# A change to a kernel

A Trainium2 kernel in raw Bass. Each change is traced through the code before it is run; then its result is given, and at the end why.

## The inputs

From the reference program:

~~~python
D_MODEL = 1024
BATCH = 1
SEQ = 512
DEPTH = 2
DEC_BATCH = 1
DEC_SEQ = 64
PAST_LEN = 512
F32 = jnp.float32
CHUNK = 64
N_EVEN = (DEPTH + 1) // 2
N_ODD = DEPTH // 2
EPS = 1e-6
A_HEADS = 4
A_DK = D_MODEL // A_HEADS
A_DV = D_MODEL // A_HEADS
A_QK = A_HEADS * A_DK
A_W = A_HEADS * A_DV
B_HEADS = 4
B_DK = D_MODEL // B_HEADS
B_DV = D_MODEL // B_HEADS
B_QK = B_HEADS * B_DK
B_W = B_HEADS * B_DV
ROPE_BASE = 10000.0
C_HEADS = 4
C_DK = D_MODEL // 2 // C_HEADS
C_DV = D_MODEL // C_HEADS
C_QK = C_HEADS * C_DK
C_W = C_HEADS * C_DV
C_RANK = 16
C_TAU = 16.0
D_DK = 128
D_DV = 128
D_HEADS = D_MODEL // D_DK
D_QK = D_HEADS * D_DK
D_W = D_HEADS * D_DV
CONV_W = 4
CONV_CH = 2 * D_QK + D_W
EVEN_IN = 2 * A_QK + 2 * A_W + 2 * B_QK + B_W + A_W + B_W + 2 * A_HEADS
ODD_IN = 2 * C_QK + C_W + C_RANK + 2 * D_QK + D_W + 2 * D_HEADS + C_W + D_W
kernel_name = 'hybrid_stream_mlstm_ret_gla_gdn'
~~~

The reference program's inputs, by name, type and shape:

~~~text
x_prompt: float32 [1, 512, 1024]
x_sample: float32 [1, 64, 1024]
c_prompt: float32 [1, 1024]
c_sample: float32 [1, 1024]
state_mlstm_C: float32 [1, 1, 4, 256, 256]
state_mlstm_n: float32 [1, 1, 4, 256]
state_mlstm_m: float32 [1, 1, 4]
state_ret: float32 [1, 1, 4, 256, 256]
state_gla: float32 [1, 1, 4, 128, 256]
state_gdn: float32 [1, 1, 8, 128, 128]
cache_gdn_conv: float32 [1, 1, 3, 3072]
w_ada: float32 [2, 1024, 3072]
b_ada: float32 [2, 3072]
g_pre: float32 [2, 1024]
g_post: float32 [2, 1024]
w_in_even: float32 [1, 1024, 9224]
b_if_even: float32 [1, 8]
g_head_even: float32 [1, 2048]
w_out_even: float32 [1, 2048, 1024]
w_in_odd: float32 [1, 1024, 7200]
w_a2: float32 [1, 16, 512]
b_a2: float32 [1, 512]
conv_w: float32 [1, 4, 3072]
a_log: float32 [1, 8]
dt_bias: float32 [1, 8]
g_head_odd: float32 [1, 2048]
w_out_odd: float32 [1, 2048, 1024]
~~~

## The kernel

This version passes the check below. Parts that the changes do not touch are left out, as marked.

~~~python
from contextlib import ExitStack
import numpy as np
import concourse.bass as bass
from concourse import mybir
F32 = mybir.dt.float32
F32R = mybir.dt.float32r
U32 = mybir.dt.uint32
ACT = mybir.ActivationFunctionType
ALU = mybir.AluOpType
AX = mybir.AxisListType
P = 128
D = 1024
KT = D // P
SEQ, DEC = 512, 64
TOK = SEQ + DEC
HALF = TOK // 2
PT = SEQ // P
T = PT + 1
EPS = 1e-6
NEG = -1e30
EVEN_H, GLA_H, GDN_H = 4, 4, 8
# ... lines 22 to 26 left out
def cols(t):
    return slice(t * P, t * P + rows(t))
def shape_constants():
# ... lines 30 to 51 left out
    for name, a in parts.items():
# ... lines 53 to 55 left out
class Signal:
    def __init__(self, sem, per, first):
        self.sem, self.per, self.first = sem, per, first
    def done(self, turn, k):
        return self.sem, turn * self.per + (self.first + k + 1)
    def before(self, turn, k):
        return self.sem, turn * self.per + (self.first + k)
class Link:
# ... lines 64 to 69 left out
    def close(self):
        assert self.k == self.step.per, (self.k, self.step.per)
class Phase:
    def __init__(self, nc, M, name, first=0):
        self.nc, self.M, self.name, self.first, self.ctx, self.counters, self.led = nc, M, name, first, ExitStack(), [], 0
    def __enter__(self):
        return self
    def __exit__(self, *exc):
        if exc[0] is None:
            self.M.left = [s.sem for s in self.counters]
        self.ctx.close()
        return False
    def clear_left(self):
        if self.M.left:
            self.nc.clear_and_free_semaphores(self.M.left)
    def clear_done(self, signals):
        self.nc.clear_and_free_semaphores([s.sem for s in signals])
        self.counters = [s for s in self.counters if s not in signals]
    def sb(self, name, shape, dt=F32):
        return self.ctx.enter_context(self.nc.sbuf_tensor(f"{self.name}_{name}", shape, dt))
    def counter(self, name, per=1, lead=0):
        first = self.first * lead
        s = Signal(self.nc.alloc_semaphore(f"{self.name}_{name}"), per, first)
        if first:
            (self.nc.gpsimd, self.nc.scalar, self.nc.vector)[self.led % 3].sem_inc(s.sem, first)
            self.led += 1
        self.counters.append(s)
        return s
    def fresh(self, name, per=1):
        s = Signal(self.nc.alloc_semaphore(f"{self.name}_{name}"), per, 0)
        self.counters.append(s)
        return s
def matmul_chain(pe, out, pairs):
    for n, (a, b) in enumerate(pairs):
        last = pe.matmul(out, a, b, start=(n == 0), stop=(n == len(pairs) - 1))
    return last
def split_matmul(pe, out, w, x, first, last):
    pe.matmul(out, w[0], x[1], start=first, stop=False)
    pe.matmul(out, w[1], x[0], start=False, stop=False)
    return pe.matmul(out, w[0], x[0], start=False, stop=last)
def log_sigmoid(act, dve, x, a, b, out, S, turn=0):
    if dve is not None:
# ... lines 112 to 115 left out
        return dve.scalar_tensor_tensor(out, x, 0.0, a, ALU.min, ALU.subtract)
# ... lines 117 to 121 left out
               "gdn": ("w_in_odd", tuple(2 * D + RANK + i * D for i in range(3)) + (6 * D + RANK + 2 * GDN_H,)),
               "output0": ("w_out_even", (0,)), "output1": ("w_out_odd", (0,))}
QUARTER = D // 4
class FirstLoads:
    def __init__(self, ph, M, IN, phase):
        name, self.at = FIRST_TILES[phase]
        self.w = IN[name][0].rearrange("(k p) n -> p k n", p=P)
        k = self.w.shape[1]
# ... lines 130 to 136 stand in the diff
    def finish(self, sp):
        sp.wait_ge(*self.loaded.done(0, 16 * len(self.at) - 1))
    def act_split(self, act, out, ct):
        act.wait_ge(*self.loaded.done(0, 16 * len(self.at) - 1))
# ... lines 141 to 147 stand in the diff
        sb = ph.sb
        rest = M["negM"][:].rearrange("p h t -> p (h t)")
        self.vec = rest[:, 0:P]
        self.conv_rows = rest[:, P:2 * P]
        self.junk = rest[:, 2 * P:2 * P + D]
        self.tc = rest[:, 2 * P + D:2 * P + D + 16]
        self.wg = rest[:, 1408:1408 + KT * 36].rearrange("p (k c) -> p k c", k=KT)
        region = M.gT[0][:].rearrange("p a t -> p (a t)")
# ... lines 156 to 174 left out
        self.high, self.tmp_ready, self.low, self.pair = f("hT_high", KT), f("hT_value", 2 * KT), f("hT_low", KT), f("hT_pair", 2)
        self.wg_hi, self.wg_lo, self.gates_psum = f("w_gates_high"), f("w_gates_low"), f("gates_psum_first", 2)
        self.first_signals = [s for s in ph.counters if s is not self.rest_loaded]
    def columns(self, b):
        return self.M["ps"][6 + b % 2][:, 8 * b:8 * b + 8].rearrange("p (c m) -> p c m", m=2)
    def sp_first(self, sp):
        M, IN = self.M, self.IN
# ... lines 182 to 192 left out
    def sp_second(self, sp):
        M, IN = self.M, self.IN
# ... lines 195 to 197 left out
    def act(self, act, high_qk):
        M, IN, PS = self.M, self.IN, self.M["ps"]
# ... lines 200 to 229 left out
        for g in range(2):
# ... lines 231 to 239 left out
            for k in range(4 * g, 4 * g + 4):
# ... lines 241 to 243 left out
                last.then_inc(self.high.sem, 1)
# ... lines 245 to 247 left out
    def pool(self, pool):
        M = self.M
# ... lines 250 to 256 left out
            pool.tensor_tensor(self.rs[0:R, t:t + 1], self.ms[0:R, t:t + 1], M.c("half", R), ALU.pow).then_inc(self.rstd.sem, 1)
        pool.wait_ge(*self.high.done(0, KT - 1))
        pool.tensor_copy(M["hT_pair"][:, :, 0:DEC], M["hT_high"][:, :, SEQ:TOK]).then_inc(self.pair.sem, 1)
        pool.wait_ge(*self.low.done(0, KT - 1))
        pool.tensor_copy(M["hT_pair"][:, :, DEC:P], M["hT_low"][:, :, SEQ:TOK]).then_inc(self.pair.sem, 1)
    def pe(self, pe):
        M, PS = self.M, self.M["ps"]
# ... lines 264 to 298 left out
    def pe_projections(self, pe, w, qk_psum):
        M, PS = self.M, self.M["ps"]
# ... lines 301 to 303 left out
        for k in range(KT):
            pe.wait_ge(*self.low.done(0, k))
            first, last = k == 0, k == KT - 1
            for half in range(2):
                to = slice(half * HALF, (half + 1) * HALF)
# ... lines 309 to 311 left out
                if last:
                    g.then_inc(self.gates_psum.sem, 1)
                    q.then_inc(qk_psum.sem, 1)
    def dve(self, dve, low_qk):
        M, PS, vec = self.M, self.M["ps"], self.M["vec"]
# ... lines 317 to 343 left out
        for b in range(4):
# ... lines 345 to 359 left out
            for k in range(4 * (b // 2), 4 * (b // 2) + 4):
# ... lines 361 to 365 left out
                dve.wait_ge(*self.high.done(0, k))
                dve.tensor_tensor(M["hT_low"][:, k, :], tmp, M["hT_high"][:, k, :].bitcast(F32), ALU.subtract).then_inc(self.low.sem, 1)
            if b == 1:
# ... lines 369 to 371 left out
                dve.tensor_tensor(self.wgl[:], self.wg, self.wgh[:].bitcast(F32), ALU.subtract).then_inc(self.wg_lo.sem, 1)
class MemoryGates:
    def __init__(self, ph, M, IN, OUT, front):
        sb, H = ph.sb, EVEN_H
        self.M, self.IN, self.OUT, self.front = M, IN, OUT, front
# ... lines 377 to 389 left out
    def sp_load(self, sp):
        IN, H = self.IN, EVEN_H
# ... lines 392 to 395 left out
        M, H = self.M, EVEN_H
# ... lines 397 to 406 left out
    def act_take(self, act):
        act.wait_ge(*self.loaded.done(0, 47))
        for half in range(2):
            act.wait_ge(*self.front.gates_psum.done(0, half))
            to = slice(half * HALF, (half + 1) * HALF)
# ... lines 412 to 429 left out
    def dve_cumulate(self, dve):
        M, H, step = self.M, EVEN_H, self.step
        dve.wait_ge(*self.S["log"].done(0, 0))
        dve.scalar_tensor_tensor(self.f, self.f, 0.0, self.a, ALU.min, ALU.subtract).then_inc(step.sem, 1)
# ... lines 434 to 438 left out
        dve.tensor_tensor(self.g, self.g, self.b, ALU.subtract).then_inc(step.sem, 1)
    def dve_rows(self, dve):
        M, H, step, mprev = self.M, EVEN_H, self.step, self.mprev
# ... lines 442 to 444 left out
        for t in range(T):
# ... lines 446 to 449 left out
            to = t + 1 if t < PT - 1 else (T if t == PT - 1 else T + 1)
            dve.wait_ge(*step.done(0, 3 + 2 * t))
            dve.tensor_tensor(mprev[:, to:to + 1], self.b[:, end:end + 1], self.a[:, end:end + 1], ALU.add).then_inc(step.sem, 1)
# ... lines 453 to 461 left out
        M, H, PS = self.M, EVEN_H, self.M["ps"]
# ... lines 463 to 471 left out
    def dve_columns(self, dve):
        M, H, bank, col, bro, arg = self.M, EVEN_H, self.M["ps"][5], self.col, self.bro, self.arg
# ... lines 474 to 481 left out
        dve.tensor_tensor(arg[:, 0], bro[:, 0], col[:, 1], ALU.subtract).then_inc(self.args_ready.sem, 1)
        dve.tensor_tensor(arg[:, 1], col[:, 0], bro[:, 1], ALU.subtract).then_inc(self.args_ready.sem, 1)
        dve.tensor_tensor(arg[:, 2], bro[:, 0], bro[:, 1], ALU.subtract).then_inc(self.args_ready.sem, 1)
# ... lines 485 to 489 left out
        M = self.M
# ... lines 491 to 496 left out
        self.M, self.IN, self.kind, self.acc, self.more_free = M, IN, kind, acc, more_free
# ... lines 498 to 519 left out
        M = self.M
# ... lines 521 to 532 left out
        M = self.M
# ... lines 534 to 541 left out
        M = self.M
# ... lines 543 to 551 left out
        M, vec, conv = self.M, self.M["vec"], self.M["conv"]
# ... lines 553 to 574 left out
class DeltaGates:
    def __init__(self, nc, ph, M, IN):
        sb, sig, H = ph.sb, ph.counter, GDN_H
        self.M, self.IN, self.H = M, IN, H
# ... lines 579 to 614 left out
    def dve_decay(self, dve):
        gi = self.gi
        dve.wait_ge(self.log_ready.sem, 1)
        dve.scalar_tensor_tensor(gi[:], gi[:], 0.0, self.ta[:], ALU.min, ALU.subtract).then_inc(self.step.sem, 1)
# ... lines 619 to 622 left out
        M, H, gi, rows_g = self.M, self.H, self.gi, self.grow
# ... lines 624 to 628 left out
        M, H, gi, rows_g = self.M, self.H, self.gi, self.grow
# ... lines 630 to 636 left out
        M, H, bank = self.M, self.H, self.M["ps"][5]
# ... lines 638 to 645 left out
        M, H, bank, col, bro, arg = self.M, self.H, self.M["ps"][5], self.col, self.bro, self.arg
# ... lines 647 to 666 left out
        self.sem = nc.alloc_semaphore(f"{ph.name}_{name}")
        ph.counters.append(self)
def heads(nc, M, IN, OUT, kind):
    H, DV = 4, 256
# ... lines 671 to 673 left out
    CT = 2 * DT
    NA = 2 if kind == "C" else 0
    NP = NA + 2 * CT
    w_in = IN["w_in_odd" if kind == "C" else "w_in_even"][0].rearrange("(k p) n -> p k n", p=P)
    q0, k0, v0 = {"A": (0, D, 2 * D), "B": (4 * D, 5 * D, 6 * D), "C": (0, 512, D)}[kind]
    gates0 = {"A": [3 * D, 7 * D], "B": [8 * D], "C": [5 * D + 32]}[kind]
    S_in = IN[{"A": "state_mlstm_C", "B": "state_ret", "C": "state_gla"}[kind]][0, 0]
    pS = OUT[{"A": "pC", "B": "pret", "C": "pgla"}[kind]][0, 0]
    sS = OUT[{"A": "sC", "B": "sret", "C": "sgla"}[kind]][0, 0]
    g_col = {"A": 32, "B": 40, "C": 48}[kind]
    g_row = {"A": 0, "B": 8, "C": 0}[kind]
    ms_scale = 1.0 / (4 * DV) if kind == "A" else 1.0 / DV
    QS = (P if kind == "C" else DV) ** -0.5
    PS = M["ps"]
    with Phase(nc, M, {"A": "mlstm", "B": "retention", "C": "gla"}[kind], first=1) as ph:
        sb, sig = ph.sb, ph.counter
        def led(name, per=1):
            return ph.counter(name, per, lead=1)
        lead = 0 if kind == "B" else 1
        if kind == "C":
            chain = DeltaGates(nc, ph, M, IN)
        place = M["x"][:].rearrange("p t d -> p (t d)")
        rqk, rv = (place[:, i * 2 * D:(i + 1) * 2 * D].rearrange("p (a k c) -> p a k c", a=2, k=KT) for i in range(2))
        qkh, qkl = M["w_high"], M["w_low"]
# ... lines 698 to 703 left out
        if kind in "AB":
            acc = sb("later_sum", [P, 2, 512]) if kind == "B" else M.gT[0][:].rearrange("p a t -> p (a t)")[
                :, 14 * TOK:14 * TOK + D].rearrange("p (m c) -> p m c", m=2)
            more = sb("later_ring", [P, 2, 512]) if kind == "B" else M.gT[0][:].rearrange("p a t -> p (a t)")[
                :, 12 * TOK:12 * TOK + D].rearrange("p (m c) -> p m c", m=2)
            later = LaterModulation(ph, M, IN, kind, acc, more, front.ada_psum if kind == "A" else None)
        qk = sb("qkT", [P, CT, TOK]) if kind == "B" else M["gT"][:, 8:8 + CT, :]
# ... lines 711 to 721 left out
        if kind == "A":
            E, arg = sb("E", [P, P]), sb("E_arg", [P, P])
            logit_ready, decay_ready = sig("logit_ready", T), sig("decay_ready", T)
        if kind in "BC":
            raw = sb("qkT_raw", [P, CT, TOK]) if kind == "B" else M["gT"][:, 12:12 + CT, :]
        if kind == "B":
            ra, rb = M["negM"][:, 0, :], M["negM"][:, 1, :]
        if kind == "C":
# ... lines 730 to 735 left out
            wal = sig("w_a2_loaded", 16)
            Lg = {n: sig("ls_" + n) for n in ("abs", "exp", "plus", "log")}
            shifted, exps, b_ready = sig("b_shifted"), sig("b_exps", 3), sig("b_ready")
            sc_ready, nS_ready = sig("state_scaled_ready", PT), led("state_new_ready", T)
        first = FirstLoads(ph, M, IN, {"A": "retention", "B": "output0", "C": "gdn"}[kind])
        NC = (NG + DV) // P
        after = {"A": (0, 2, 2, 4, 4, 6), "B": (0, 2, 4, 6), "C": (1, 2, 3, 4)}[kind]
        wql = [sig(f"w_qk_loaded{i}", 16 * CT // 2) for i in range(2)]
        wvl = [sig(f"w_v_loaded{i}", 16 * NC // 2) for i in range(2)]
        qk_high, qk_low, v_high, v_low = sig("w_qk_split_high", CT), sig("w_qk_split_low", CT), sig("w_v_split_high", NC), led("w_v_split_low", NC)
        sl = sig("state_loaded", 32 if kind == "A" else 16)
        p_st, s_st = led("prompt_state_stored", 32 if kind == "A" else 16), led("sample_state_stored", 32 if kind == "A" else 16)
        qk_psum, qk_copied, qk_ready = sig("qk_psum", NP, lead=NP), led("qk_copied", NP), sig("qk_ready")
        filled = sig("filled")
        gates_psum, tanh_done, scores_psum, scores_ready, nums_psum, squared, mean_ready, rstd_ready = (sig(n, T) for n in (
            "gates_psum", "tanh_done", "scores_psum", "scores_ready", "nums_psum", "squared", "mean_ready", "rstd_ready"))
        (gates_used, v_psum, v_copied, kw_ready, intra_copied, state_psum, state_ready, g_ready, gT_psum, gT_copied) = (
            led(n, T) for n in ("gates_used", "v_psum", "v_copied", "kw_ready", "intra_copied", "state_psum", "state_ready",
                                "g_ready", "gT_psum", "gT_copied"))
        num_ready = led("num_ready", PT)
        v_half, gates_half, gates_summed = sig("sample_v_half"), sig("sample_gates_half"), sig("sample_gates_summed")
        if kind == "A":
            den, hg_ready = sig("den_step", 4 * T), led("h_gated_ready", T)
        NL = {"A": 0, "B": 11, "C": 5}[kind]
        lk = sig("vector_step", NL)
        def q_side(t):
            return slice(0, DT), cols(t)
        def qk_slot_free(eng, h, ct):
            if ct >= 2:
                eng.wait_ge(*qk_psum.done(h, NA + 2 * (ct - 2) + 1))
            else:
                eng.wait_ge(*qk_psum.done(h - 1, NA + 2 * (CT - 2 + ct) + 1))
        def high_qk(act, h, ct):
            if h is None:
# ... lines 770 to 772 left out
            act.activation(qkh[:, ct % 2], rqk[:, ct % 2], ACT.Copy).then_inc(qk_high.sem, 1)
        def low_qk(dve, h, ct):
            if h is None:
# ... lines 776 to 778 left out
            dve.tensor_tensor(qkl[:, ct % 2], rqk[:, ct % 2], qkh[:, ct % 2].bitcast(F32), ALU.subtract).then_inc(qk_low.sem, 1)
# ... lines 780 to 784 left out
        def low_v(dve, h, c):
# ... lines 786 to 788 left out
            dve.tensor_tensor(vl[:, :, c * P:(c + 1) * P], rv[:, c % 2], vh[:, :, c * P:(c + 1) * P].bitcast(F32), ALU.subtract
                              ).then_inc(v_low.sem, 1)
        with nc.Block() as block:
            @block.sync
            def _(sp):
# ... lines 794 to 800 left out
                def turn(h, ahead):
                    early = 2 if kind != "A" and isinstance(h, int) and h == 0 else 0
                    if kind == "C":
                        sp.wait_ge(*qk_psum.before(h, 0))
# ... lines 805 to 814 left out
                    if ahead is not None:
# ... lines 816 to 829 left out
                else:
                    for ct in range(2):
                        sp.sem_inc(wql[ct].sem, 16)
# ... lines 833 to 843 left out
                first.start(sp)
                if later:
                    later.sp_finish(sp)
                first.finish(sp)
                sp.wait_ge(*p_st.before(H - 1 if kind == "A" else H, 0))
                sp.wait_ge(*s_st.before(H - 1 if kind == "A" else H, 0))
                if kind == "B":
                    sp.wait_ge(M.states_stored, 64)
                if lead:
# ... lines 853 to 855 left out
                if kind == "B":
# ... lines 857 to 860 left out
            def _(pool):
# ... lines 862 to 864 left out
                with pool.Fori(0, H) as h:
                    for t in range(T):
                        R = rows(t)
                        pool.wait_ge(*squared.done(h, t))
                        pool.sem_inc(M.passed, 1)
                        pool.tensor_scalar(sm[0:R, 4:5], sm[0:R, 3:4], ms_scale, EPS, ALU.mult, ALU.add).then_inc(mean_ready.sem, 1)
                        pool.wait_ge(*mean_ready.done(h, t))
                        pool.tensor_tensor(sm[0:R, 5:6], sm[0:R, 4:5], M.c("half", R), ALU.pow).then_inc(rstd_ready.sem, 1)
# ... lines 873 to 875 left out
            def _(pe):
                def turn_g(h, t):
                    pe.wait_ge(*g_ready.done(h, t))
                    pe.wait_ge(*gT_copied.before(h, t))
                    pe.sem_inc(M.passed, 1)
# ... lines 881 to 886 left out
                def turn(h, previous):
                    pe.wait_ge(*(nS_ready if kind == "C" else state_ready).before(h, 0))
                    if kind == "C":
                        pe.wait_ge(*wal.done(h, 15))
                        for n in range(2):
                            pe.wait_ge(*qk_copied.before(h, 0))
                            pe.matmul(PS[n][:, 0:HALF], wa[:], M["a1T"][0:RANK, n * HALF:(n + 1) * HALF],
                                      start=True, stop=True).then_inc(qk_psum.sem, 1)
                        if previous is not None:
                            turn_g(previous, T - 1)
                    for ct in range(CT):
                        pe.wait_ge(*qk_low.done(h, ct))
# ... lines 899 to 904 stand in the diff
                            to = slice(half * HALF, (half + 1) * HALF)
                            for k in range(KT):
                                last = split_matmul(pe, PS[half][:, 0:HALF], (qkh[:, ct % 2, k, :], qkl[:, ct % 2, k, :]),
                                                    (M["hT_high"][:, k, to], M["hT_low"][:, k, to]), k == 0, k == KT - 1)
                            last.then_inc(qk_psum.sem, 1)
                        if kind != "C" and ct == 0 and previous is not None:
                            turn_g(previous, T - 1)
                    def project(t, c0, n, bank):
                        if t == PT:
                            for k in range(KT):
                                pair = M["hT_pair"][:, k, :]
                                pe.matmul(PS[bank][:, 0:n], pair, vl[:, k, c0:c0 + n], start=(k == 0), stop=False)
                                last = pe.matmul(PS[bank][:, 0:n], pair, vh[:, k, c0:c0 + n], start=False, stop=(k == KT - 1))
                            return last
                        out = PS[bank][:, 0:n]
                        for k in range(KT):
                            last = split_matmul(pe, out, (M["hT_high"][:, k, cols(t)], M["hT_low"][:, k, cols(t)]),
                                                (vh[:, k, c0:c0 + n], vl[:, k, c0:c0 + n]), k == 0, k == KT - 1)
                        return last
                    def project_gates(t):
                        pe.wait_ge(*gates_used.before(h, t))
                        project(t, 0, NG, 2).then_inc(gates_psum.sem, 1)
                    def project_v(t):
                        pe.wait_ge(*v_copied.before(h, t))
                        project(t, NG, DV, 3).then_inc(v_psum.sem, 1)
                    for t in range(T):
# ... lines 931 to 933 left out
                        if t == 0:
# ... lines 935 to 937 left out
                            if kind == "A" and previous is None:
                                chain.pe_columns(pe)
                            pe.wait_ge(*(qk_copied.done(h, NP - 1) if kind == "A" else qk_ready.done(h, 0)))
# ... lines 941 to 949 left out
                        if t and kind != "C":
                            pe.wait_ge(*num_ready.before(h, t - 1))
                            pe.wait_ge(*(sl.done(h, sl.per - 1) if t == PT else state_ready.before(h, t)))
# ... lines 953 to 960 left out
                        pe.sem_inc(M.passed, 1)
                        matmul_chain(pe, PS[6][0:R, 0:NV], pairs).then_inc(nums_psum.sem, 1)
                        pe.wait_ge(*kw_ready.done(h, t))
                        pe.wait_ge(*(nS_ready if kind == "C" else state_ready).before(h, t))
                        pe.sem_inc(M.passed, 1)
# ... lines 966 to 968 left out
                        if t:
                            turn_g(h, t - 1)
                if kind == "A":
                    front.pe(pe)
                turn(0, None)
                if kind == "C":
                    turn(1, 0)
# ... lines 976 to 982 stand in the diff
                    for n in range(NP):
                        ct, half = (n - NA) // 2, n % 2
                        act.wait_ge(*qk_psum.done(h, n))
                        to = slice(half * HALF, (half + 1) * HALF)
                        if n < NA:
                            act.sem_inc(M.passed, 1)
                            act.activation(la[:, to], PS[half][:, 0:HALF], ACT.Identity, bias=M["vec"][:, bass.ds(h + 64, 1)]
                                           ).then_inc(qk_copied.sem, 1)
                            if n == NA - 1:
                                log_sigmoid(act, None, None, lb[:], lc[:], None, Lg, h)
                        else:
                            scale = QS if (ct >= DT) == (kind == "A") else 1.0
                            act.activation((qk if kind == "A" else raw)[:, ct, to], PS[half][:, 0:HALF], ACT.Copy,
                                           scale=scale).then_inc(qk_copied.sem, 1)
# ... lines 997 to 1008 left out
                        if n == NP - 2:
                            act.wait_ge(*s_st.before(h, 0))
                            if kind == "B":
# ... lines 1012 to 1019 left out
                    for t in range(T):
# ... lines 1021 to 1046 left out
                        elif kind == "B" and t:
# ... lines 1048 to 1059 left out
                        if t >= PT - 1:
                            i = t - PT + 1
                            act.wait_ge(*state_ready.done(h, t))
                            st = M.states_stored if kind == "A" and ahead is None else (p_st, s_st)[i].sem
# ... lines 1064 to 1070 left out
                elif kind == "B":
                    act.sem_inc(qk_high.sem, 2)
# ... lines 1073 to 1084 left out
            def _(dve):
# ... lines 1086 to 1090 left out
                def turn(h, ahead, gates=False):
# ... lines 1092 to 1111 left out
                    elif kind == "B":
                        for i in range(2):
# ... lines 1114 to 1124 left out
                            dve.wait_ge(*qk_copied.done(h, 4 * i + 3))
                            x1, x2 = raw[:, 2 * i, :], raw[:, 2 * i + 1, :]
                            for a, b, out, op in ((x1, x2, 0, ALU.subtract), (x2, x1, 1, ALU.add)):
# ... lines 1128 to 1130 left out
                                if (i, out) == (1, 1):
                                    last.then_inc(qk_ready.sem, 1)
                                else:
                                    link(last)
                    elif kind == "C":
                        dve.wait_ge(*qk_copied.done(h, NA - 1))
# ... lines 1137 to 1155 left out
                        dve.wait_ge(*qk_copied.done(h, NA + 1))
# ... lines 1157 to 1159 left out
                        dve.wait_ge(*qk_copied.done(h, NP - 1))
                        dve.tensor_tensor(qk[:, 1, :], raw[:, 1, :], lc[:], ALU.mult).then_inc(qk_ready.sem, 1)
                    for t in range(T):
# ... lines 1163 to 1171 left out
                        if kind == "C":
                            dve.sem_inc(M.passed, 1)
                            dve.copy_predicated(sT[0:R, 0:R], M.c("mask", R)[:, 0:R].bitcast(U32), PS[4][0:R, 0:R]).then_inc(scores_ready.sem, 1)
                            dve.tensor_copy(kw[0:R, :], PS[4][0:R, P:2 * P]).then_inc(kw_ready.sem, 1)
                        else:
                            if kind == "A":
                                by, kc = E[0:R, 0:R], M["mcols"][0:R, 1, t, bass.ds(h, 1)]
                            else:
                                by = M["const"][0:R, bass.ds(h * P + M.at["decay"][0], R)]
                                kc = M["const"][0:R, bass.ds(h + M.at["k_decay"][0] + H * (t // PT), 1)]
                            dve.tensor_tensor(sT[0:R, 0:R], PS[4][0:R, 0:R], by, ALU.mult).then_inc(scores_ready.sem, 1)
                            dve.tensor_scalar(kw[0:R, :], PS[4][0:R, P:(1 + DT) * P], kc, None, ALU.mult).then_inc(kw_ready.sem, 1)
                        if kind == "C" and t == PT:
                            dve.wait_ge(*sl.done(h, sl.per - 1))
                            dve.wait_ge(*state_ready.before(h, t))
                            dve.tensor_scalar(Sc[:], S[:, 0, :], eend[:, 0, t:t + 1], None, ALU.mult).then_inc(sc_ready.sem, 1)
                        if t == PT:
# ... lines 1189 to 1192 left out
                            dve.wait_ge(*sl.done(h, sl.per - 1))
# ... lines 1194 to 1197 left out
                        if t:
                            dve.wait_ge(*state_ready.before(h, t))
# ... lines 1200 to 1211 left out
                        if kind == "C":
                            dve.tensor_scalar(nS[:], PS[0][:, 0:NV], eend[:, 1, t:t + 1], None, ALU.mult).then_inc(nS_ready.sem, 1)
                            dve.wait_ge(*nS_ready.done(h, t))
                            if t == 0:
                                dve.tensor_copy(S[:, 0, :], nS[:]).then_inc(state_ready.sem, 1)
                            else:
                                dve.scalar_tensor_tensor(S[:, 0, :], S[:, 0, :], eend[:, 2, t:t + 1], nS[:], ALU.mult, ALU.add
                                                         ).then_inc(state_ready.sem, 1)
                        else:
# ... lines 1221 to 1227 left out
                            last.then_inc(state_ready.sem, 1)
# ... lines 1229 to 1281 left out
                elif kind == "B":
                    dve.sem_inc(qk_low.sem, 2)
# ... lines 1284 to 1286 left out
                if lead:
# ... lines 1288 to 1291 left out
                with dve.Fori(2 if kind == "C" else lead, H - 1) as h:
                    turn(h, h + 1)
                turn(H - 1, None)
def gdn_heads(nc, M, IN, OUT):
    H = GDN_H
    NL = len(LEVELS)
    W = 3 + SEQ + 3 + DEC
    C = W - 3
    S0 = SEQ + 3
    PS = M["ps"]
# ... lines 1302 to 1306 left out
    def conv_cols(t):
        return slice(t * P, (t + 1) * P) if t < PT else slice(S0, S0 + DEC)
    with Phase(nc, M, "gdn", first=1) as ph:
        sb, sig = ph.sb, ph.counter
        place = M["x"][:].rearrange("p t d -> p (t d)")
        wraw = place[:, 0:4 * D].rearrange("p (a k c) -> p a k c", a=4, k=KT)
# ... lines 1313 to 1320 left out
        E = sb("E", [P, 2, TOK])
# ... lines 1322 to 1326 left out
        u, o_a, o_even, o_odd, g, sqj = (place[:, 4 * D + i * P:4 * D + (i + 1) * P] for i in range(6))
# ... lines 1328 to 1334 left out
        names = {"w_loaded0": 16, "w_loaded1": 16, "w_loaded2": 16, "w_loaded3": 16, "state_loaded": 16, "prompt_stored": 16,
                 "sample_stored": 16, "G_loaded": 16, "arg_ready": 1, "E_ready": 2, "proj_psum": 8, "proj_copied": 8,
# ... lines 1337 to 1340 left out
                 "A1_ready": 1, "XT1_ready": 1, "X1_psum": 1, "X1_copied": 1,
                 "N_psum": 2 * NL, "N_copied": 2 * NL, "Z_psum": 2 * NL, "Z_copied": 2 * NL, "ZZ_psum": 2 * NL, "Y_ready": 2 * NL,
                 "YY_psum": 2 * NL, "XT_ready": 2 * NL, "X_psum": 2 * (NL - 1), "X_copied": 2 * (NL - 1), "sample_XT": 1, "w_psum": 1, "w_copied": 1, "kv_scaled": 1, "kg_scaled": 1, "bv_scaled": 1,
                 "u_psum": T, "u_copied": T, "o_psum": T, "o_copied": T, "o_ready": PT, "squared": T, "mean_ready": T, "rstd_ready": T,
                 "state_psum": T, "state_ready": T, "g_ready": T, "gT_psum": T, "gT_copied": T}
        names.update({"w_split_high": 4, "w_split_low": 4})
        led = {n: 1 for n in (
            "proj_copied", "cache_saved", "z_ready", "ss_ready", "tok_psum", "kq_psum", "attn_ready", "kv_scaled", "kg_scaled", "prompt_stored",
            "sample_stored", "state_ready", "u_copied", "o_psum", "o_copied", "o_ready", "g_ready", "gT_psum")}
        led.update(proj_psum=8, gT_copied=T)
        s = {n: sig(n, k, lead=led.get(n, 0)) for n, k in names.items()}
        first = FirstLoads(ph, M, IN, "output1")
        cleared = sig("cleared")
        cacheT_psum, cacheT_copied, cache_stored = sig("cache_psum", 2), sig("cache_copied", 2), sig("cache_stored", 32)
        def tiles(x, t):
            return x[0:rows(t), t * P:t * P + rows(t)]
        def bank(n, t):
            return PS[n[0]][:, t * P:(t + 1) * P] if t < PT else PS[5][0:DEC, n[1]:n[1] + DEC]
        def blocks(x):
            return x.rearrange("p (t c) -> p t c", t=PT)
        def each_block(c):
# ... lines 1362 to 1369 left out
        def half(i):
            return slice(2 * i * P, 2 * (i + 1) * P)
        def project(pe, h, a, b):
            for i in range(a, b) if h is not None else ():
                n, k = divmod(i, KT)
                ct, half = divmod(n, 2)
                if k == 0:
                    if half == 0:
                        pe.wait_ge(*s["w_split_low"].done(h, ct))
                    pe.wait_ge(*(s["proj_copied"].done(h, n - 2) if n >= 2 else s["proj_copied"].before(h, 0)))
                to = slice(half * HALF, (half + 1) * HALF)
                last = split_matmul(pe, PS[half][:, 0:HALF], (wh[:, ct % 2, k, :], wl[:, ct % 2, k, :]),
                                    (M["hT_high"][:, k, to], M["hT_low"][:, k, to]), k == 0, k == KT - 1)
                if k == KT - 1:
                    last.then_inc(s["proj_psum"].sem, 1)
        def slot_free(eng, h, ct):
            if ct >= 2:
                eng.wait_ge(*s["proj_psum"].done(h, 2 * (ct - 2) + 1))
            else:
                eng.wait_ge(*s["proj_psum"].done(h - 1, 2 * (ct + 2) + 1))
        def high(act, h, ct):
            if h is None:
# ... lines 1392 to 1395 left out
        def low(dve, h, ct):
            if h is None:
# ... lines 1398 to 1400 left out
            dve.tensor_tensor(wl[:, ct % 2], wraw[:, ct], wh[:, ct % 2].bitcast(F32), ALU.subtract).then_inc(s["w_split_low"].sem, 1)
        def take_projection(act, h, n):
            if h is None:
# ... lines 1404 to 1410 left out
            act.wait_ge(*s["proj_psum"].done(h, n))
            if ct == 3:
                act.activation(zr[:, half * HALF:(half + 1) * HALF], PS[half][:, 0:HALF], ACT.Copy).then_inc(s["proj_copied"].sem, 1)
            elif half == 0:
                act.activation(pj[:, ct, 3:3 + HALF], PS[0][:, 0:HALF], ACT.Copy).then_inc(s["proj_copied"].sem, 1)
            else:
                act.activation(pj[:, ct, 3 + HALF:3 + SEQ], PS[1][:, 0:SEQ - HALF], ACT.Copy)
                act.activation(pj[:, ct, 6 + SEQ:W], PS[1][:, SEQ - HALF:HALF], ACT.Copy).then_inc(s["proj_copied"].sem, 1)
# ... lines 1419 to 1425 left out
        def tanh_z(act, h):
            if h is None:
                return
            act.wait_ge(*s["proj_copied"].done(h, 7))
            act.activation(tz, zr, ACT.Tanh, scale=0.5).then_inc(s["tanh_z"].sem, 1)
        def convolve(dve, h, ct, j0=0, j1=4):
# ... lines 1432 to 1440 left out
            dve.wait_ge(*s["proj_copied"].done(h, 2 * ct + 1))
# ... lines 1442 to 1464 left out
        def turn_g(pe, h, t):
            pe.wait_ge(*s["g_ready"].done(h, t))
            pe.wait_ge(*s["gT_copied"].before(h, t))
            pe.sem_inc(M.passed, 1)
            pe.transpose(gT_bank(t), g[0:rows(t), :], M.c("ident", rows(t), rows(t))).then_inc(s["gT_psum"].sem, 1)
        def pe_turn(pe, h, ahead, previous):
            pe.wait_ge(*s["silu_ready"].done(h, 2))
            pe.wait_ge(*s["state_ready"].before(h, 0))
# ... lines 1473 to 1477 left out
            pe.sem_inc(M.passed, 1)
# ... lines 1479 to 1484 left out
            pe.sem_inc(M.passed, 1)
# ... lines 1486 to 1490 left out
            if ahead is None:
                pe.wait_ge(*s["cache_saved"].before(H, 0))
                pe.wait_ge(*s["proj_copied"].before(H, 0))
# ... lines 1494 to 1499 left out
            pe.sem_inc(M.passed, 1)
# ... lines 1501 to 1514 left out
            pe.sem_inc(M.passed, 1)
# ... lines 1516 to 1568 left out
            for t in range(T):
# ... lines 1570 to 1572 left out
                if t:
                    pe.wait_ge(*s["state_ready"].before(h, t))
# ... lines 1575 to 1580 left out
                pe.sem_inc(M.passed, 1)
# ... lines 1582 to 1590 left out
                pe.sem_inc(M.passed, 1)
# ... lines 1592 to 1596 left out
        def act_turn(act, h, ahead, second):
# ... lines 1598 to 1666 left out
            for t in range(T):
# ... lines 1668 to 1685 left out
                if t >= PT - 1:
                    i = t - PT + 1
                    act.wait_ge(*s["state_ready"].done(h, t))
                    act.dma_start(OUT[("pgdn", "sgdn")[i]][0, 0][bass.ds(h, 1)].rearrange("a p v -> p (a v)"), St[i][:]
                                  ).then_inc(s[("prompt_stored", "sample_stored")[i]].sem, 16)
        def dve_turn(dve, h, ahead, second):
# ... lines 1692 to 1749 left out
            for n in range(NL):
# ... lines 1751 to 1753 left out
                elif n == 2:
                    silu_conv(dve, ahead, 0)
                    dve.wait_ge(*s["Z_psum"].done(h, 2 * n + 1))
                    dve.tensor_tensor(XT[0:DEC, SEQ:TOK], XT[0:DEC, SEQ:TOK], odd_bank(PT), ALU.subtract).then_inc(s["sample_XT"].sem, 1)
# ... lines 1758 to 1773 left out
            for t in range(T):
# ... lines 1775 to 1780 left out
                if t == 0:
                    dve.tensor_copy(S[:], PS[4][:, 0:P]).then_inc(s["state_ready"].sem, 1)
                else:
                    dve.wait_ge(*s["state_ready"].before(h, t))
                    dve.scalar_tensor_tensor(S[:], S[:], M["gcols"][:, 4, t, bass.ds(h, 1)], PS[4][:, 0:P], ALU.mult, ALU.add
                                             ).then_inc(s["state_ready"].sem, 1)
# ... lines 1787 to 1797 left out
                elif t == 1:
                    low(dve, second, 0)
# ... lines 1800 to 1804 left out
        def pool_turn(pool, h):
            pool.wait_ge(*s["ss_ready"].done(h, 0))
            pool.sem_inc(M.passed, 1)
# ... lines 1808 to 1819 left out
            for t in range(T):
                R = rows(t)
                pool.wait_ge(*s["squared"].done(h, t))
                pool.sem_inc(M.passed, 1)
                pool.tensor_scalar(sm[0:R, t % 2, 1:2], sm[0:R, t % 2, 0:1], 1.0 / P, EPS, ALU.mult, ALU.add).then_inc(s["mean_ready"].sem, 1)
                pool.wait_ge(*s["mean_ready"].done(h, t))
                pool.tensor_tensor(sm[0:R, t % 2, 2:3], sm[0:R, t % 2, 1:2], M.c("half", R), ALU.pow).then_inc(s["rstd_ready"].sem, 1)
        with nc.Block() as block:
            @block.sync
            def _(sp):
# ... lines 1830 to 1835 left out
                for ct in range(4):
                    sp.sem_inc(s[f"w_loaded{ct}"].sem, 16)
# ... lines 1838 to 1844 left out
                first.start(sp)
# ... lines 1846 to 1850 left out
                first.finish(sp)
                sp.wait_ge(*cache_stored.done(0, 31))
            @block.gpsimd
            def _(pool):
                ph.clear_left()
                pool.memset(mh[:], -0.5)
                with pool.Fori(0, H) as h:
# ... lines 1858 to 1864 stand in the diff
                pe_turn(pe, H - 1, None, H - 2)
                turn_g(pe, H - 1, T - 2)
                turn_g(pe, H - 1, T - 1)
            @block.scalar
            def _(act):
                act.sem_inc(s["w_split_high"].sem, 2)
                for n in range(8):
                    take_projection(act, 0, n)
                    if n in (1, 3):
                        high(act, 0, n // 2 + 2)
                    if n == 5:
                        high(act, 1, 0)
# ... lines 1877 to 1883 left out
            def _(dve):
                dve.sem_inc(s["w_split_low"].sem, 2)
                dve.memset(pj[:, :, 0:3], 0.0).then_inc(cleared.sem, 1)
                for ct in range(3):
                    if ct < 2:
                        low(dve, 0, ct + 2)
# ... lines 1890 to 1896 left out
                low(dve, 1, 0)
# ... lines 1898 to 1905 left out
def output(nc, M, IN, OUT, l):
# ... lines 1907 to 1910 left out
    H = GDN_H
    RANKS, ALPHA, BETA = 0, 32, 64
    PS = M["ps"]
# ... lines 1914 to 1919 left out
    with Phase(nc, M, f"output{l}") as ph:
        sb, sig = ph.sb, ph.counter
# ... lines 1922 to 1933 left out
        sq, half = sb("squares", [P, QUARTER]), sb("sample_half", [DEC, QUARTER])
# ... lines 1935 to 1944 left out
        if NORM:
            first = FirstLoads(ph, M, IN, "gla")
# ... lines 1947 to 1961 left out
        with nc.Block() as block:
# ... lines 1963 to 2027 left out
                    pool.tensor_tensor(rstd[0:R, t:t + 1], mean[0:R, t:t + 1], M.c("half", R), ALU.pow).then_inc(rstd_sig.sem, 1)
# ... lines 2029 to 2033 left out
            def _(pe):
# ... lines 2035 to 2068 left out
                def project_gates(half):
                    to = slice(half * HALF, (half + 1) * HALF)
# ... lines 2071 to 2091 left out
            def _(act):
# ... lines 2093 to 2166 left out
                if NORM:
# ... lines 2168 to 2171 left out
                    for half_ in range(2):
                        to = slice(half_ * HALF, (half_ + 1) * HALF)
                        act.wait_ge(*gates_psum.done(0, half_))
                        act.activation(M["a1T"][0:RANK, to], PS[half_][RANKS:RANKS + RANK, 0:HALF], ACT.Copy).then_inc(gates_copied.sem, 1)
                        act.activation(M["gi"][:, 0, to], PS[half_][ALPHA:ALPHA + H, 0:HALF], ACT.Identity, bias=ndt[:], scale=-1.0
                                       ).then_inc(gates_copied.sem, 1)
                        act.activation(M["gi"][:, 1, to], PS[half_][BETA:BETA + H, 0:HALF], ACT.Copy).then_inc(gates_copied.sem, 1)
            @block.vector
            def _(dve):
# ... lines 2181 to 2186 left out
                def low_g(pos):
                    t = ORDER[pos]
                    for k in (0, 8) if pos else (0,):
# ... lines 2190 to 2193 left out
                        dve.tensor_tensor(lo, gT[:, k:k + n, cols(t)], hi.bitcast(F32), ALU.subtract).then_inc(g_lo.sem, 1)
# ... lines 2195 to 2238 left out
                def low_h(pos):
                    t = ORDER[pos]
                    dve.wait_ge(*h_hi.done(0, pos))
                    if t == PT:
                        dve.wait_ge(*pair_hi.done(0, 0))
                        dve.tensor_tensor(M["hT_pair"][:, :, DEC:P], ht[:, pos % 2, :, 0:DEC], M["hT_pair"][:, :, 0:DEC].bitcast(F32),
                                          ALU.subtract).then_inc(pair_lo.sem, 1)
                    dve.tensor_tensor(hT[:, 1, :, cols(t)], ht[:, pos % 2, :, 0:rows(t)], hT[:, 0, :, cols(t)].bitcast(F32),
                                      ALU.subtract).then_inc(h_lo.sem, 1)
# ... lines 2248 to 2251 left out
                for q in range(NQ):
                    for pos in range(T):
# ... lines 2254 to 2261 left out
                        if NORM and (q, pos) == (NQ - 1, 1):
                            dve.wait_ge(*wg_hi.done(0, 0))
                            dve.tensor_tensor(wgl[:], wg, wgh[:].bitcast(F32), ALU.subtract).then_inc(wg_lo.sem, 1)
# ... lines 2265 to 2285 left out
def build(nc, IN, OUT, at):
    with ExitStack() as ctx:
        def sb(name, shape):
            return ctx.enter_context(nc.sbuf_tensor(name, shape, F32))
        M = Memory()
        M.at = at
        M.left = []
        M.passed = ctx.enter_context(nc.semaphore("passed"))
        M.const_loaded = ctx.enter_context(nc.semaphore("const_loaded"))
        M.gates_stored = ctx.enter_context(nc.semaphore("gates_stored"))
        M.states_stored = ctx.enter_context(nc.semaphore("states_stored"))
        M.early = at["levels"][0]
        M["const"] = sb("const", [P, max(b for _, b in at.values())])
        M["x"] = sb("x", [P, T, D])
        M.region_at = nc.sbuf_base
# ... lines 2301 to 2311 left out
        M.gT = [at_region(f"gT{l}", l, [P, 16, TOK], F32) for l in range(2)]
        M.hT = [at_region(f"hT{l}", 1 - l, [P, 2, KT, TOK], F32R) for l in range(2)]
        M.g_high = [at_region(f"gT_high{l}", 1 - l, [P, 16, TOK], F32R) for l in range(2)]
        M.g_low = [at_region(f"gT_low{l}", l, [P, 16, TOK], F32R) for l in range(2)]
        def first_weights(layer, l):
            M["w_high"], M["w_low"] = (layer.enter_context(nc.sbuf_tensor(f"w_{n}{l}", [P, 2, KT, P], F32R)) for n in ("high", "low"))
# ... lines 2318 to 2349 left out
def kernel(**inputs):
# ... lines 2351 to 2357 left out
    for name, a in arrays.items():
        IN[name[3:]] = nc.dram_tensor(name, a.shape, F32, kind="ExternalInput").ap()
# ... lines 2360 to 2364 left out
~~~

## The check

Each version is built for the chip and then run in the instruction-level simulator with its race detector on. The run must end, and the outputs must be finite and agree with the reference within bounds. A version can fail by a data race, a semaphore race, a deadlock, NaN or inf, wrong values, a read of memory that it has not written, or a refusal by the build. The simulator fills memory that was never written with NaN and refuses most reads of bytes that still belong to an earlier tile. The race detector takes semaphore waits and drains, with what follows from them, as order. Queue order serves between TensorE's matmuls and transposes, except in the row-tile case below; on another engine it does not order a compute instruction's write after an earlier compute instruction's read, whatever the distance. It also counts as data races, when nothing orders them, two engines on one PSUM bank and 32-partition quadrant, reads included; two matmuls from different row tiles of one tiling mode into one bank and quadrant; and two Pool instructions in which different Q7 cores both read or both write the same 16 partitions, the cores being counted from each operand's start partition. A wait on an engine's compute instruction covers its earlier compute instructions. Most reads of SBUF or PSUM bytes last written under another tensor's name are refused, padding included.

## Change 1, to the kernel above

~~~diff
--- before.py
+++ after.py
@@ -130,7 +130,7 @@
         self.n = QUARTER if phase.startswith("output") else P
         self.place = M["x"][:].rearrange("p t d -> p (t d)")[:, 0:len(self.at) * k * self.n].rearrange("p (a k c) -> p a k c", a=len(self.at), k=k)
         self.loaded = ph.counter("first_loaded", 16 * len(self.at))
-        self.high = ph.counter("first_high", 2)
+        self.high, self.low = ph.counter("first_high", 2), ph.counter("first_low", 2)
     def start(self, sp):
         for i in range(len(self.at)):
             sp.dma_start(self.place[:, i], self.w[:, :, self.at[i]:self.at[i] + self.n]).then_inc(self.loaded.sem, 16)
@@ -141,7 +141,7 @@
         act.activation(out[:, ct], self.place[:, ct], ACT.Copy).then_inc(self.high.sem, 1)
     def dve_split(self, dve, out, high, ct):
         dve.wait_ge(*self.high.done(0, ct))
-        dve.tensor_tensor(out[:, ct], self.place[:, ct], high[:, ct].bitcast(F32), ALU.subtract)
+        dve.tensor_tensor(out[:, ct], self.place[:, ct], high[:, ct].bitcast(F32), ALU.subtract).then_inc(self.low.sem, 1)
 class Front:
     def __init__(self, nc, ph, M, IN, ada_at):
         self.M, self.IN = M, IN
@@ -899,6 +899,9 @@
                         if kind == "A" and previous is None and ct == 0:
                             front.pe_projections(pe, (qkh[:, 0], qkl[:, 0]), qk_psum)
                             continue
+                        if kind == "B" and previous is None and ct == 0:
+                            pe.sem_inc(qk_psum.sem, 2)
+                            continue
                         for half in range(2):
                             n = NA + 2 * ct + half
                             pe.wait_ge(*(qk_copied.done(h, n - 2) if n >= 2 else qk_copied.before(h, 0)))
@@ -976,7 +979,18 @@
                     chain.pe_columns(pe)
                 with pe.Fori(2 if kind == "C" else 1, H) as h:
                     turn(h, h - 1)
+                def next_projection(half):
+                    to = slice(half * HALF, (half + 1) * HALF)
+                    for k in range(KT):
+                        split_matmul(pe, PS[half][:, 0:HALF], (qkh[:, 0, k, :], qkl[:, 0, k, :]),
+                                     (M["hT_high"][:, k, to], M["hT_low"][:, k, to]), k == 0, k == KT - 1)
+                if kind != "B":
+                    pe.wait_ge(*first.low.done(0, 0))
+                    pe.wait_ge(*(nS_ready if kind == "C" else state_ready).done(H - 1, T - 1))
+                    next_projection(0)
                 turn_g(H - 1, T - 1)
+                if kind != "B":
+                    next_projection(1)
             @block.scalar
             def _(act):
                 def turn(h, ahead, gates=False):
@@ -1858,7 +1872,8 @@
                     pool_turn(pool, h)
             @block.tensor
             def _(pe):
-                project(pe, 0, 0, 8 * KT)
+                pe.sem_inc(s["proj_psum"].sem, 2)
+                project(pe, 0, 2 * KT, 8 * KT)
                 pe_turn(pe, 0, 1, None)
                 with pe.Fori(1, H - 1) as h:
                     pe_turn(pe, h, h + 1, h - 1)
~~~

### Trace

1. Hunks in order.
   - `FirstLoads` gains the counter `first_low`, 2 per turn.
   - `dve_split` now increments it.
   - In `heads`, kind B with `previous is None` and ct 0 replaces the projection by `pe.sem_inc(qk_psum.sem, 2)`.
   - The PE tail of kinds A and C gains `next_projection(0)` and `(1)`. They write PS[0] and PS[1], columns 0:HALF (288 fp32 = 1152 bytes, inside one 2 KiB bank), and read `qkh[:, 0]`, `qkl[:, 0]`, `hT_high` and `hT_low`.
   - In `gdn_heads`, PE opens with `sem_inc(proj_psum, 2)` and starts `project` at item 2*KT.

2. Counter `first_low`. `ph.counter(name, 2)` has lead 0, so `first` is 0, no initial increment is issued and `led` does not move. `done(0, 0)` is value 1. The only incrementer is `dve_split`, on one in-order engine, so value 1 can only mean ct 0. `Front.low` is an attribute of another object and allocates as `hT_low`, so the names differ. `first_signals` is filtered inside `Front.__init__`; whether that precedes `FirstLoads` is in unprinted lines, but `first_high` stands under the same condition. One more semaphore joins `ph.counters` and is cleared through `M.left` like the others.

3. Does value 1 of `first_low` cover both operands? `dve_split` waits `self.high.done(0, ct)`, incremented by the ACT copy that writes `out[:, ct]`, then writes the low half and increments. PE waiting on low therefore follows the ACT write too. ct 1 goes to slot 1 and is not read by `next_projection`.

4. Is the weight in slot 0 the tile the next phase would have used? Phase B opens with `act.sem_inc(qk_high.sem, 2)` and `dve.sem_inc(qk_low.sem, 2)`, taking slots 0 and 1 as already split for head 0. GDN does the same with `w_split_high` and `w_split_low`, and reads `wh[:, ct % 2, k, :]`. The three matmuls per k, the operand order and the start/stop flags of `next_projection` are those of the loops removed: k=0 starts, k=7 stops. `hT_*` belongs to the layer, and the following phase reads it unchanged. That `wh` in GDN is `M["w_high"]` is in an omitted line, though the two sem_incs make sense only so.

5. Are banks 0 and 1 free at the tail? In `turn(h)` the first writes to them follow `state_ready.before(h, 0)` (C: `nS_ready`) and `qk_copied.before(h, 0)`.
   - The tail waits `done(H - 1, T - 1)`. With T=5, H=4 and lead T=5 that is 3*5 + 5 + 4 + 1 = 25, equal to `before(4, 0)` = 4*5 + 5, and exactly the total ever reached.
   - The `qk_copied` wait is absent from the tail. Kind A: PE itself waited `qk_copied.done(h, NP - 1)` at t=0 of turn H-1. Kind C: PE waited `qk_ready.done(h, 0)`, whose DVE producer follows `dve.wait_ge(*qk_copied.done(h, NP - 1))`. Both cover the ACT reads.
   - The DVE state reads, `PS[0][:, 0:NV]` for C, precede `nS_ready`. For A the increment sits on the last state update, and a wait on it covers earlier DVE instructions.

   The tail stands exactly where turn H would have stood, so no bank conflict follows.

6. Between the two projections stands `turn_g(H - 1, T - 1)`. Its bank is omitted. In the steady turn of A, both halves of ct 0 are written before `turn_g(previous)` while ACT may be copying banks 0 and 1. In C the two gate projections fill these banks before it. A transpose into bank 0 or 1 would already be a bank conflict with ACT's reads, which nothing orders before it, so it goes elsewhere and cannot overwrite these results or clear their bits.

7. Does waiting for `first.low` ahead of the last transpose make a cycle? The split needs `first.start(sp)`, then ACT, then DVE. For A, the steady turn gives `qk_low.done(h + 1, 0)` before `turn_g(h, T - 1)`. The ACT and DVE programs therefore already place ct 0's split ahead of anything needing that transpose, if `h is None` in `high_qk` and `low_qk` leads to the first-load splits; those lines are omitted. For C, the steady turn takes `turn_g(previous)` before `qk_low`, so that proof is weaker: a split placed after the last gT copy would hang. The splits for `ahead` belong to `turn(H-1, None)`, and SP starts the first loads before its waits for the stored states. Nothing printed puts the last gT copy in front of them. The question stays open only through unprinted lines.

8. Phase B semaphores. NP=8 and lead is 8, so `qk_psum` starts at 8. `sem_inc 2` gives 10; ACT waits `done(0, 0)`=9 and `done(0, 1)`=10. ct 1, half 0 then waits `qk_copied.done(0, 0)` before writing bank 0 and raises the count to 11. The turn total stays 8. The `continue` skips `turn_g`, but that needs `previous is not None`, so nothing is lost. A single +2 met by waits at +1 and +2 on one producer is not ambiguous: the next increment sits on a later matmul of the same queue.

9. GDN semaphores. `proj_psum` has lead 8, then +2 gives 10. `project(pe, 0, 16, 64)` begins at n=2, ct 1, half 0: it waits `w_split_low.done(0, 1)` = 2 and `proj_copied.done(0, 0)`, then writes bank 0. The last is n=7, giving 16 = 8 + 8. ACT's `high(act, 0, 2)` refills slot 0 after `proj_psum.done(0, 1)` = 10.

10. That refill and the ACT reads of banks 0 and 1 depend on matmuls of the previous phase that carry no increment. `sem_inc` is sequencer work and, by the Trainium skill's PSUM page, no completion signal for engine instructions. What orders them? Only the boundary between the two Blocks. Before this change the last `dve_split` had no increment, and PE of the next phase read its result after a DVE `sem_inc`. The boundary likely drains engines. The same boundary closes the PE case.

11. Does anything touch banks 0 or 1 at the next phase's start? PE in B goes straight to `turn(0, None)`, GDN straight to `project`. `cacheT` work waits on `proj_copied.before(H, 0)`. `LaterModulation` is partly omitted, but it faced the same early filling of these banks before the change.

12. Weighing. Counts, banks and operands agree at every printed line. The riskiest new access is the next phase's ACT copy of PS[0] and PS[1] written by unsignalled matmuls, closed by the Block boundary. The remaining doubt is a hang in kind C's tail from the split's place. The forecast is a pass.

Verdict before the run: it passes the check (chance of passing: 82 in 100).

### Result

The version failed with a semaphore race.

~~~text
SemaphoreRace: PE (I-10648) waits for semaphore $156 gdn_proj_copied >= 2, which can be met by Pool (I-10471) (incremented it to 1), Activation (I-12046) (incremented it to 2) and also by Activation (I-12046) (incremented it to 2), Activation (I-12049) (incremented it to 3): on hardware the wait may pass after either.
~~~

## Trying a fix

`gdn_proj_copied` has lead 1, here incremented by Pool. The refused PE wait is n=2's `proj_copied.done(0, 0)`, value 2. It can count Pool and Activation I-12046, or I-12046 and I-12049 without Pool; the last two are likely the copies for n=0 and n=1. Formerly n=0 waited `proj_copied.before(h, 0)`, value 1, before its matmuls raised `proj_psum`, so both copies followed Pool. `project(pe, 0, 2 * KT, 8 * KT)` skips that wait, and the bare `sem_inc` releases both copies. A repair must order the lead before this release; waiting for the lead alone at n=2 is too late. The skipped ct 0 in kind B loses the same wait on `qk_copied`, whose lead is also 1, and needs the same cure.

~~~diff
--- before.py
+++ after.py
@@ -901,4 +901,5 @@
                             continue
                         if kind == "B" and previous is None and ct == 0:
+                            pe.wait_ge(*qk_copied.before(h, 0))
                             pe.sem_inc(qk_psum.sem, 2)
                             continue
@@ -1873,4 +1874,5 @@
             @block.tensor
             def _(pe):
+                pe.wait_ge(*s["proj_copied"].before(0, 0))
                 pe.sem_inc(s["proj_psum"].sem, 2)
                 project(pe, 0, 2 * KT, 8 * KT)
~~~

PE now waits for value 1 before releasing the copies in both phases. Activation cannot supply that value, because its waits for 9 and 10 need PE's added 2, so the lead comes first and the later wait for 2 has one set of increments. The leads are issued by `counter` before the Block, so no cycle arises, and totals stay 8 per turn. A hidden race over banks or weights at the phase boundary remains the main risk. Chance of passing: 84 in 100.

The patched version passed the check.

The pass confirms the `proj_copied` cause, and the patch cures the fault for the check; it was not run on a chip. The tail projections stay; PE only meets the lead first. "needs the same cure" is unproven for kind B: the printed led counters give `qk_copied` index 4, the scalar engine, whose queue also makes the copies. That hunk was not run alone and may add order that was not needed. For kind B "Activation cannot supply that value" holds only of the copies, since by that index the scalar engine itself issues the lead. Nor was "must order the lead before this release" the only way: a lead issued by the engine that makes the copies would have been ordered before them without a wait by PE.

## Why change 1 failed

The rule is that every set of increments able to meet a wait must be the set it counted, or the others that could stand in for a counted one must be ordered after the wait or after those counted. `counter` spreads leads over three engines by `self.led % 3`; among the printed led names `proj_copied` has index 3, hence Pool. PE's wait at n=0 had joined that engine to ACT. By the code's arithmetic a chip is likely unharmed (not run): either set contains the copy that frees bank 0, and a late lead only delays PE.

On a chip. Only the checker objects to this; by the code and the pages no harm to the result on a chip follows (not run).

The trace in hindsight. Step 9 stopped short; its numbers hold. It says `project` at n=2 "waits `w_split_low.done(0, 1)` = 2 and `proj_copied.done(0, 0)`", but it never valued the second wait or asked who brings the semaphore there. The skipped trips n=0 and n=1 were the ones that waited for the lead alone ahead of head 0's copies.

Step 8 likewise named `qk_copied.done(0, 0)` but tested ambiguity only for the +2 on `qk_psum`. By the printed counters that lead sits on ACT itself, which likely spared phase B.

Step 5 has a wrong number. `led(n, T)` calls `ph.counter(name, per, lead=1)`, so `state_ready` starts at 1, not 5. `done(3, 4)` is 15 + 1 + 4 + 1 = 21, equal to `before(4, 0)` = 20 + 1. Its conclusion stands.

The hang left open in step 7 did not appear in the patched version.

To carry over. When a change skips a loop's first trips, list the waits that go with them, and for each counter with an initial increment check each wait that counts this increment: it should still be ordered before the other engine's increments or be a `sem_inc` issued earlier by the same engine, or else the increments that could stand in for it must be ordered after the wait or after the counted ones.
